# Scalar-engine ordering in the first projection phase of each layer, and vector pipeline drains in the mLSTM convolution

A Trainium2 kernel in raw Bass, reviewed for correctness before it was run.

## The reference

~~~python
import math
import jax, jax.numpy as jnp
from jax import lax
import numpy as np
D_MODEL = 2048
BATCH = 1
SEQ = 256
DEPTH = 2
EPS = 1e-6
NEG = -1e30
F32 = jnp.float32
A_HEADS = 8
A_HEAD_DIM = 128
A_BLOCK = 256
A_TOPK = 3
A_QCHUNK = 64
T5_BUCKETS = 32
T5_MAX_DIST = 128
B_HEADS = 4
B_QK_DIM = 128
B_V_DIM = 256
B_CONV = 4
B_CHUNK = 64
C_HEADS = 8
C_Q_RANK = 512
C_KV_RANK = 256
C_NOPE = 128
C_ROPE = 64
C_V_DIM = 128
C_QBLOCK = 128
ROPE_THETA = 10000.0
A_W = A_HEADS * A_HEAD_DIM
B_QK_W = B_HEADS * B_QK_DIM
B_V_W = B_HEADS * B_V_DIM
C_W = C_HEADS * C_V_DIM
BRANCH_WIDTH = 1024
N_BRANCH = 3
SPLIT_SIZES = (A_W, A_W, A_W, A_W,
               B_QK_W, B_QK_W, B_V_W, B_HEADS, B_HEADS,
               B_V_W, B_V_W,
               C_Q_RANK, C_KV_RANK, C_ROPE, C_W,
               N_BRANCH * D_MODEL)
D_IN = int(sum(SPLIT_SIZES))
SPLIT_POINTS = tuple(int(v) for v in np.cumsum(SPLIT_SIZES)[:-1])
kernel_name = 'hybrid_moba_mlstm_mla_block'
def rmsnorm(x, g):
    xf = x.astype(F32)
    y = xf * lax.rsqrt(jnp.mean(xf * xf, axis=-1, keepdims=True) + EPS)
    return (y * g.astype(F32)).astype(x.dtype)
def to_heads(t, n_heads):
    b, s, w = t.shape
    return t.reshape(b, s, n_heads, w // n_heads).transpose(0, 2, 1, 3)
def from_heads(t):
    b, h, s, d = t.shape
    return t.transpose(0, 2, 1, 3).reshape(b, s, h * d)
def t5_bucket(dist):
    max_exact = T5_BUCKETS // 2
    d = jnp.maximum(dist, 0)
    large = max_exact + (jnp.log(jnp.maximum(d, 1).astype(F32) / max_exact)
                         / math.log(T5_MAX_DIST / max_exact) * (T5_BUCKETS - max_exact)).astype(jnp.int32)
    large = jnp.minimum(large, T5_BUCKETS - 1)
    return jnp.where(d < max_exact, d, large)
def rope(x, pos):
    half = x.shape[-1] // 2
    inv = ROPE_THETA ** (-jnp.arange(half, dtype=F32) / half)
    ang = pos.astype(F32)[:, None] * inv[None, :]
    cos, sin = jnp.cos(ang), jnp.sin(ang)
    x1 = x[..., :half].astype(F32)
    x2 = x[..., half:].astype(F32)
    return jnp.concatenate([x1 * cos - x2 * sin, x1 * sin + x2 * cos], axis=-1).astype(x.dtype)
def causal_conv(x, w, b):
    k = w.shape[0]
    s = x.shape[1]
    xp = jnp.pad(x, ((0, 0), (k - 1, 0), (0, 0)))
    return sum(xp[:, j:j + s] * w[j] for j in range(k)) + b
def moba_attention(q, k, v, t5_table):
    bsz, h, s, hd = q.shape
    nb = -(-s // A_BLOCK)
    pad = nb * A_BLOCK - s
    padw = ((0, 0), (0, 0), (0, pad), (0, 0))
    kb = jnp.pad(k, padw).reshape(bsz, h, nb, A_BLOCK, hd)
    vb = jnp.pad(v, padw).reshape(bsz, h, nb, A_BLOCK, hd)
    k_mean = jnp.mean(kb.astype(F32), axis=3)
    q_block = jnp.arange(s) // A_BLOCK
    gate = jnp.einsum('bhsd,bhnd->bhsn', q.astype(F32), k_mean)
    is_past = jnp.arange(nb)[None, :] < q_block[:, None]
    gate = jnp.where(is_past, gate, NEG)
    n_sel = min(A_TOPK, nb)
    _, sel = lax.top_k(gate, n_sel)
    nc = s // A_QCHUNK
    q_c = q.reshape(bsz, h, nc, A_QCHUNK, hd).transpose(2, 0, 1, 3, 4)
    sel_c = sel.reshape(bsz, h, nc, A_QCHUNK, n_sel).transpose(2, 0, 1, 3, 4)
    bias_table = t5_table.T.astype(F32)
    b_idx = jnp.arange(bsz)[:, None, None, None]
    h_idx = jnp.arange(h)[None, :, None, None]
    offs = jnp.arange(A_BLOCK)
    scale = hd ** -0.5
    def one_chunk(args):
        ci, qq, ss = args
        qpos = ci * A_QCHUNK + jnp.arange(A_QCHUNK)
        own = (ci * A_QCHUNK) // A_BLOCK
        k_sel = kb[b_idx, h_idx, ss]
        v_sel = vb[b_idx, h_idx, ss]
        kpos_sel = ss[..., None] * A_BLOCK + offs
        bias_sel = bias_table[h_idx[..., None], t5_bucket(qpos[:, None, None] - kpos_sel)]
        valid = (jnp.arange(n_sel)[None, :] < (qpos // A_BLOCK)[:, None])[:, :, None]
        s_sel = jnp.einsum('bhqd,bhqnkd->bhqnk', qq, k_sel, preferred_element_type=F32) * scale + bias_sel
        s_sel = jnp.where(valid, s_sel, NEG)
        k_own = lax.dynamic_index_in_dim(kb, own, axis=2, keepdims=False)
        v_own = lax.dynamic_index_in_dim(vb, own, axis=2, keepdims=False)
        dist_own = qpos[:, None] - (own * A_BLOCK + offs)[None, :]
        s_own = (jnp.einsum('bhqd,bhkd->bhqk', qq, k_own, preferred_element_type=F32) * scale
                 + bias_table[:, t5_bucket(dist_own)])
        s_own = jnp.where(dist_own >= 0, s_own, NEG)
        s_all = jnp.concatenate([s_sel.reshape(bsz, h, A_QCHUNK, n_sel * A_BLOCK), s_own], axis=-1)
        p = jax.nn.softmax(s_all, axis=-1)
        p_sel = p[..., :n_sel * A_BLOCK].reshape(bsz, h, A_QCHUNK, n_sel, A_BLOCK).astype(v.dtype)
        p_own = p[..., n_sel * A_BLOCK:].astype(v.dtype)
        return (jnp.einsum('bhqnk,bhqnkd->bhqd', p_sel, v_sel, preferred_element_type=F32)
                + jnp.einsum('bhqk,bhkd->bhqd', p_own, v_own, preferred_element_type=F32))
    out = lax.map(one_chunk, (jnp.arange(nc), q_c, sel_c))
    return out.transpose(1, 2, 0, 3, 4).reshape(bsz, h, s, hd)
def mlstm_chunkwise(q, k, v, i_pre, f_pre):
    bsz, h, s, dk = q.shape
    dv = v.shape[-1]
    L = B_CHUNK
    nc = s // L
    def chunks(t):
        return jnp.moveaxis(t.reshape(bsz, h, nc, L, *t.shape[3:]), 2, 0)
    qc = chunks(q.astype(F32))
    kc = chunks(k.astype(F32) * (dk ** -0.5))
    vc = chunks(v.astype(F32))
    lic = chunks(i_pre.astype(F32))
    lfc = chunks(jax.nn.log_sigmoid(f_pre.astype(F32)))
    causal = jnp.tril(jnp.ones((L, L), dtype=bool))
    def step(carry, xs):
        C, n, m = carry
        qq, kk, vv, li, lf = xs
        b = jnp.cumsum(lf, axis=-1)
        a = b + m[..., None]
        D = jnp.where(causal, b[..., :, None] - b[..., None, :] + li[..., None, :], -jnp.inf)
        m_t = jnp.maximum(a, jnp.max(D, axis=-1))
        w_inter = jnp.exp(a - m_t)
        sc = jnp.einsum('bhld,bhsd->bhls', qq, kk) * jnp.exp(D - m_t[..., None])
        num = (w_inter[..., None] * jnp.einsum('bhld,bhde->bhle', qq, C)
               + jnp.einsum('bhls,bhse->bhle', sc, vv))
        den = w_inter * jnp.einsum('bhld,bhd->bhl', qq, n) + jnp.sum(sc, axis=-1)
        hh = num / jnp.maximum(jnp.abs(den), jnp.exp(-m_t))[..., None]
        b_last = b[..., -1]
        g = b_last[..., None] - b + li
        m_new = jnp.maximum(b_last + m, jnp.max(g, axis=-1))
        decay = jnp.exp(b_last + m - m_new)
        wk = jnp.exp(g - m_new[..., None])[..., None] * kk
        C_new = decay[..., None, None] * C + jnp.einsum('bhsd,bhse->bhde', wk, vv)
        n_new = decay[..., None] * n + jnp.sum(wk, axis=-2)
        return (C_new, n_new, m_new), hh
    init = (jnp.zeros((bsz, h, dk, dv), F32), jnp.zeros((bsz, h, dk), F32), jnp.zeros((bsz, h), F32))
    _, hs = lax.scan(step, init, (qc, kc, vc, lic, lfc))
    return jnp.moveaxis(hs, 0, 2).reshape(bsz, h, s, dv)
def head_layernorm(hh, g):
    t = hh.transpose(0, 2, 1, 3).astype(F32)
    mu = jnp.mean(t, axis=-1, keepdims=True)
    var = jnp.mean(jnp.square(t - mu), axis=-1, keepdims=True)
    t = (t - mu) * lax.rsqrt(var + EPS)
    b, s, h, d = t.shape
    return t.reshape(b, s, h * d) * g.astype(F32)
def causal_block_attention(q, k, v):
    bsz, h, s, dq = q.shape
    nq = s // C_QBLOCK
    qb = q.reshape(bsz, h, nq, C_QBLOCK, dq).transpose(2, 0, 1, 3, 4)
    kpos = jnp.arange(s)
    scale = dq ** -0.5
    def blk(args):
        bi, q_b = args
        qpos = bi * C_QBLOCK + jnp.arange(C_QBLOCK)
        logits = jnp.einsum('bhqd,bhkd->bhqk', q_b, k, preferred_element_type=F32) * scale
        logits = jnp.where(kpos[None, :] <= qpos[:, None], logits, NEG)
        p = jax.nn.softmax(logits, axis=-1).astype(v.dtype)
        return jnp.einsum('bhqk,bhkd->bhqd', p, v, preferred_element_type=F32)
    out = lax.map(blk, (jnp.arange(nq), qb))
    return out.transpose(1, 2, 0, 3, 4).reshape(bsz, h, s, -1)
def mla_attention(cq, ckv, kr, q_norm, kv_norm, w_uq, w_ukv, pos):
    bsz, s, _ = cq.shape
    q = jnp.einsum('bsr,re->bse', rmsnorm(cq, q_norm), w_uq)
    q = q.reshape(bsz, s, C_HEADS, C_NOPE + C_ROPE).transpose(0, 2, 1, 3)
    kv = jnp.einsum('bsr,re->bse', rmsnorm(ckv, kv_norm), w_ukv)
    kv = kv.reshape(bsz, s, C_HEADS, C_NOPE + C_V_DIM).transpose(0, 2, 1, 3)
    q = jnp.concatenate([q[..., :C_NOPE], rope(q[..., C_NOPE:], pos)], axis=-1)
    k_rope = rope(kr[:, None], pos)
    k = jnp.concatenate([kv[..., :C_NOPE], jnp.broadcast_to(k_rope, (bsz, C_HEADS, s, C_ROPE))], axis=-1)
    v = kv[..., C_NOPE:]
    return causal_block_attention(q, k, v)
def setup_inputs(seed: int = 0) -> dict:
    key = jax.random.key(seed)
    ks = jax.random.split(key, 17)
    nrm = jax.random.normal
    return {
        'x': nrm(ks[0], (BATCH, SEQ, D_MODEL), F32),
        'norm_gain': 1.0 + 0.02 * nrm(ks[1], (DEPTH, D_MODEL), F32),
        'w_in': nrm(ks[2], (DEPTH, D_MODEL, D_IN), F32) * D_MODEL ** -0.5,
        't5_table': 0.5 * nrm(ks[3], (T5_BUCKETS, A_HEADS), F32),
        'mlstm_conv_w': nrm(ks[4], (DEPTH, B_CONV, 2 * B_QK_W), F32) * B_CONV ** -0.5,
        'mlstm_conv_b': 0.01 * nrm(ks[5], (DEPTH, 2 * B_QK_W), F32),
        'mlstm_i_bias': 0.1 * nrm(ks[6], (DEPTH, B_HEADS), F32),
        'mlstm_f_bias': jnp.linspace(3.0, 6.0, B_HEADS, dtype=F32)[None, :] + 0.1 * nrm(ks[7], (DEPTH, B_HEADS), F32),
        'mlstm_out_norm': 1.0 + 0.02 * nrm(ks[8], (DEPTH, B_V_W), F32),
        'mla_q_norm': 1.0 + 0.02 * nrm(ks[9], (DEPTH, C_Q_RANK), F32),
        'mla_kv_norm': 1.0 + 0.02 * nrm(ks[10], (DEPTH, C_KV_RANK), F32),
        'mla_w_uq': nrm(ks[11], (DEPTH, C_Q_RANK, C_HEADS * (C_NOPE + C_ROPE)), F32) * C_Q_RANK ** -0.5,
        'mla_w_ukv': nrm(ks[12], (DEPTH, C_KV_RANK, C_HEADS * (C_NOPE + C_V_DIM)), F32) * C_KV_RANK ** -0.5,
        'w_branch': nrm(ks[13], (DEPTH, N_BRANCH, BRANCH_WIDTH, D_MODEL), F32) * BRANCH_WIDTH ** -0.5,
        'w_out': nrm(ks[14], (DEPTH, D_MODEL, D_MODEL), F32) * D_MODEL ** -0.5,
        'final_norm': 1.0 + 0.02 * nrm(ks[15], (D_MODEL,), F32),
    }
def reference(x, norm_gain, w_in, t5_table, mlstm_conv_w, mlstm_conv_b, mlstm_i_bias, mlstm_f_bias,
              mlstm_out_norm, mla_q_norm, mla_kv_norm, mla_w_uq, mla_w_ukv, w_branch, w_out, final_norm):
    bsz, s, _ = x.shape
    pos = jnp.arange(s, dtype=jnp.int32)
    for l in range(DEPTH):
        h = rmsnorm(x, norm_gain[l])
        proj = jnp.einsum('bsd,de->bse', h, w_in[l])
        (qa, ka, va, za, qb, kb, vb, ib, fb, ob, zb, cq, ckv, kr, zc, gt) = jnp.split(proj, SPLIT_POINTS, axis=-1)
        ya = moba_attention(to_heads(qa, A_HEADS), to_heads(ka, A_HEADS), to_heads(va, A_HEADS), t5_table)
        ya = from_heads(ya) * jax.nn.silu(za.astype(F32))
        qk = jax.nn.silu(causal_conv(jnp.concatenate([qb, kb], axis=-1), mlstm_conv_w[l], mlstm_conv_b[l]))
        qb2, kb2 = jnp.split(qk, 2, axis=-1)
        i_pre = (ib + mlstm_i_bias[l]).transpose(0, 2, 1)
        f_pre = (fb + mlstm_f_bias[l]).transpose(0, 2, 1)
        hb = mlstm_chunkwise(to_heads(qb2, B_HEADS), to_heads(kb2, B_HEADS), to_heads(vb, B_HEADS), i_pre, f_pre)
        yb = (head_layernorm(hb, mlstm_out_norm[l]) * jax.nn.sigmoid(ob.astype(F32))
              * jax.nn.silu(zb.astype(F32)))
        hc = mla_attention(cq, ckv, kr, mla_q_norm[l], mla_kv_norm[l], mla_w_uq[l], mla_w_ukv[l], pos)
        yc = from_heads(hc) * jax.nn.silu(zc.astype(F32))
        ys = jnp.stack([ya, yb, yc], axis=2).astype(h.dtype)
        branch = jnp.einsum('bsnw,nwd->bsnd', ys, w_branch[l])
        gates = jax.nn.sigmoid(gt.reshape(bsz, s, N_BRANCH, D_MODEL))
        merged = jnp.sum(gates * branch, axis=2)
        x = (x + jnp.einsum('bsd,de->bse', merged, w_out[l])).astype(x.dtype)
    return rmsnorm(x, final_norm)
_drawn_inputs = setup_inputs
def setup_inputs(seed=0):
    import zlib
    import numpy as np
    out = dict(_drawn_inputs(seed))
    spreads = {}
    factors = {'norm_gain': 4.736,
     'mlstm_conv_b': 39.9,
     'mlstm_i_bias': 200.0,
     'mlstm_out_norm': 8.0,
     'mla_q_norm': 8.0,
     'mla_kv_norm': 8.0,
     'final_norm': 20.748}
    for name, (base, spread) in spreads.items():
        noise = np.random.default_rng([zlib.crc32(name.encode()), seed]).standard_normal(out[name].shape)
        drawn = base * np.exp(spread * noise) if base else spread * noise
        out[name] = __import__('jax').numpy.asarray(drawn.astype(out[name].dtype))
    for name, factor in factors.items():
        out[name] = (out[name] * factor).astype(out[name].dtype)
    return out
~~~

## The kernel before

This version deadlocked:

~~~text
DeadlockException: Deadlock detected!
simulate(): machine quiescent with 15 timeline(s) still parked — deadlock:
  core 0 I-3063: parked on SemWait { wait: SyncWait { sync_type: semaphore, id: 114, ant_name: Some("piece_src"), wait_mode: sem_ge_reg, wait_value: None, wait_reg: Some("Activation_tmp_3060") }, receive_overhead_ns: 4 }
  core 0 I-376: parked on DeviceAcquire { device: Engine { engine: PE, component: WAIT_STAGE }, role: OTHER, parts: DeviceParts { mask: 65535, mode: 0 } }
  core 0 I-376: parked on SemWait { wait: SyncWait { sync_type: semaphore, id: 113, ant_name: Some("acc_free"), wait_mode: sem_ge_reg, wait_value: None, wait_reg: Some("PE_tmp_373") }, receive_overhead_ns: 29 }
  core 0 I-377: parked on DeviceAcquire { device: Engine { engine: PE, component: WAIT_STAGE }, role: OTHER, parts: DeviceParts { mask: 65535, mode: 0 } }
  core 0 I-378: parked on DeviceAcquire { device: Engine { engine: PE, component: WAIT_STAGE }, role: OTHER, parts: DeviceParts { mask: 65535, mode: 0 } }
  core 0 I-379: parked on DeviceAcquire { device: Engine { engine: PE, component: WAIT_STAGE }, role: OTHER, parts: DeviceParts { mask: 65535, mode: 0 } }
  core 0 I-381: parked on DeviceAcquire { device: Engine { engine: PE, component: WAIT_STAGE }, role: OTHER, parts: DeviceParts { mask: 65535, mode: 0 } }
[cut]
~~~

Parts that the change does not touch are left out, as marked.

~~~python
import numpy as np
import concourse.bass as bass
from concourse import mybir
F32, F32R = mybir.dt.float32, mybir.dt.float32r
ALU, ACT, AX = mybir.AluOpType, mybir.ActivationFunctionType, mybir.AxisListType
P = 128
L = 2
S = 256
D = 2048
DT = D // P
EPS = 1e-6
NEG = -1e30
RING = 4
AHEAD = 3
C_A, C_B, C_H, C_U, C_C, C_G, C_M, C_O = 0, 24, 48, 80, 108, 172, 268, 316
CHUNKS = 348
G_A, G_B, G_H, G_U, G_C, G_G, G_M, G_O = 0, 3, 6, 10, 20, 28, 44, 52
WIDTHS = [3] + [4] * 11 + [3] * 4 + [4] * 40
BEFORE = [sum(WIDTHS[:g]) for g in range(len(WIDTHS) + 1)]
EARLY = [BEFORE[g] - g for g in range(len(WIDTHS) + 1)]
STRIPS, EARLIES = BEFORE[-1], EARLY[-1]
TOTAL = L * CHUNKS + RING
FREE = 1
PC_G, PC_N, PC_Q, PC_KV, PC_Y, PC_M = 0, 8, 16, 17, 18, 24
PIECES = 28
EARLY_PIECES = 4
Q_NG, Q_CONV, Q_ON, Q_QN, Q_KVN, Q_IB, Q_FB, NPAR = 0, 16, 56, 64, 68, 70, 71, 72
A_SCALE = 128 ** -0.5
C_SCALE = 192 ** -0.5
B_SCALE = 128 ** -0.5 / 4
LOG1P = [1 / 15, 1 / 13, 1 / 11, 1 / 9, 1 / 7, 1 / 5, 1 / 3]
def build(nc, w, xin, consts, params, table, onehot, out):
    bias_scratch = nc.dram_tensor("bias_scratch", (8, P * 384), F32).ap()
    x_saved_dram = nc.dram_tensor("x_saved_dram", (P, DT * S), F32).ap()
# ... lines 35 to 114 left out
    acc = nc.alloc_psum_tensor("acc", [P, 4, 512], F32)
    ps_s = nc.alloc_psum_tensor("ps_s", [P, 512], F32)
    ps_t = nc.alloc_psum_tensor("ps_t", [P, 512], F32)
    ps_o = nc.alloc_psum_tensor("ps_o", [P, 512], F32)
    ps_g = nc.alloc_psum_tensor("ps_g", [P, 512], F32)
# ... lines 120 to 169 left out
    def _(pe):
        mm = nc.tensor.matmul
        def chunk(c, free, j, operand, k0, begin, end, strips=4):
            slot = j % RING
            pe.wait_ge(split_ready, c + (j + 1))
            for s in range(strips):
                if begin:
                    pe.wait_ge(acc_free, free(s))
                for kk in range(2):
                    mm(acc[:, s, :], w_hi[:, slot, kk, s * P:(s + 1) * P], operand[:, k0 + kk, :],
                       start=begin and kk == 0, stop=False)
                    last = mm(acc[:, s, 0:S], w_lo[:, slot, kk, s * P:(s + 1) * P], operand[:, k0 + kk, 0:S],
                              start=False, stop=end and kk == 1)
                if end and s < strips - 1:
                    last.then_inc(strip_done, 1)
            last.then_inc(chunk_used, 1)
        def after_four(e, group=0):
            return lambda s: e + (4 * group + s + 1)
        def after_layer_group(e0, group):
            def free(s):
                g = max((g for g in range(group) if WIDTHS[g] > s), default=None)
                return e0 + ((s - 4 if g is None else BEFORE[g] + s) + 5)
            return free
# ... lines 193 to 227 left out
        with pe.Fori(0, L) as l:
# ... lines 229 to 231 left out
            for j in range(24):
# ... lines 233 to 235 left out
                chunk(c, after_layer_group(e0, j // 8), j, act, 2 * (j % 8), j % 8 == 0, j % 8 == 7,
                      strips=WIDTHS[j // 8])
                if j == 3:
                    sum_squares(l + 1)
# ... lines 240 to 277 left out
            for j in range(28):
                if j < 16:
                    chunk(c, after_layer_group(e0, G_U + j // 8), j, act, 2 * (j % 8), j % 8 == 0, j % 8 == 7)
                elif j < 24:
                    if j == 16:
                        pe.wait_ge(piece_lo, pieces + PC_Y)
                    chunk(c, after_layer_group(e0, G_U + 2 + (j - 16) // 2), j, cq_act, 2 * (j % 2), j % 2 == 0,
                          j % 2 == 1, strips=3)
                else:
                    chunk(c, after_layer_group(e0, G_U + 6 + j - 24), j, ckv_act, 0, True, True)
# ... lines 288 to 325 left out
                    if j in (8, 14):
                        head_values(h + ((j - 8) // 6 + 1))
            def gate_and_branch(c, e, j):
                if j < 8:
                    chunk(c, after_four(e), j, act, 2 * j, j == 0, j == 7)
                else:
                    chunk(c, after_four(e, 1), j, y_act, 2 * (j - 8), j == 8, j == 11)
            with pe.Fori(0, 2) as n:
                with pe.Fori(0, 4) as i:
                    c = pe.snap(l * CHUNKS + C_G + n * 48 + i * 12)
                    e = pe.snap(l * STRIPS + BEFORE[G_G] + n * 32 + i * 8)
                    h = pe.snap(l * 16 + 8 + n * 4 + i)
                    for j in range(12):
                        if j == 8:
                            pe.wait_ge(piece_lo, pieces + n * 2 + (PC_Y + 2))
                        gate_and_branch(c, e, j)
                        if j == 1:
                            pe.wait_ge(a_staged, l * 8 + n * 4 + i + 1)
                            head_scores([a_in[:, 0]], [a_in[:, 1]], a_in[:, 2])
                        if j == 4:
                            head_transposes(h + 1)
                        if j == 5:
                            head_values(h + 1)
            with pe.Fori(0, 4) as i:
                c = pe.snap(l * CHUNKS + C_M + i * 12)
                e = pe.snap(l * STRIPS + BEFORE[G_M] + i * 8)
                for j in range(12):
                    if j == 8:
                        pe.wait_ge(piece_lo, pieces + (PC_Y + 6))
                    gate_and_branch(c, e, j)
            with pe.Fori(0, 4) as i:
                c = pe.snap(l * CHUNKS + C_O + i * 8)
                e = pe.snap(l * STRIPS + BEFORE[G_O] + 4 * i)
                for j in range(8):
                    if j % 2 == 0:
                        pe.wait_ge(piece_lo, pieces + (PC_M + j // 2 + 1))
                    chunk(c, after_four(e), j, act, 2 * j, j == 0, j == 7)
        sum_squares(L + 1)
    @block.scalar
    def _(a):
        def split_ahead(c, j):
            m = j + AHEAD
            a.wait_ge(raw_in[m % RING], 4 * c + (16 * (m // RING) + 16))
            a.wait_ge(chunk_used, c + j + FREE)
            nc.scalar.activation(w_hi[:, m % RING], raw[:, m % RING], ACT.Copy).then_inc(hi_ready, 1)
        def empty(c, early, j, strips=4):
            for s in range(strips):
                if s < strips - 1:
                    a.wait_ge(strip_done, early + (s + 1))
                else:
                    a.wait_ge(chunk_used, c + (j + 1) + FREE)
                nc.scalar.copy(carry[:, s], acc[:, s, S:2 * S]).then_inc(carry_ready, 1)
        def gate_tanh(e):
            a.wait_ge(acc_free, e + 8)
            nc.scalar.activation(th[:], ev[:], ACT.Tanh, scale=0.5).then_inc(th_ready, 1)
        def piece(dst, src, scale=1.0):
            nc.scalar.activation(dst, src, ACT.Copy, scale=scale).then_inc(piece_hi, 1)
        def head_vt(count, z=None):
            a.wait_ge(h_scores, count)
            if z is not None:
                nc.scalar.activation(z_tanh[:], z, ACT.Tanh, scale=0.5)
            nc.scalar.copy(v_t[:], ps_g[:, 0:S])
        def exps(bias0, bias1, scale, done, sums):
            kw = ({}, {}) if not sums else (dict(accum_out=den[:, 1:2]), dict(accum_out=den[:, 0:1]))
            nc.scalar.activation(probs[:, 0:256], t_log[:, 0:256], ACT.Exp, bias=bias1, scale=scale, **kw[0])
            nc.scalar.activation(probs[:, 256:384], t_log[:, 256:384], ACT.Exp, bias=bias0, scale=scale,
                                 **kw[1]).then_inc(done, 1)
        def head_exp(count):
            a.wait_ge(h_max, count)
            exps(row_max[:, 0:1], row_max[:, 1:2], 1.0, h_exp, True)
        def head_pt(count):
            a.wait_ge(h_pt, count)
            nc.scalar.copy(probs_t[:], ps_t[:, 0:384]).then_inc(h_ptc, 1)
        def two_strips(k):
            return act[:, 2 * k:2 * k + 2, 0:S], (ev, th)[k // 2 % 2][:, 2 * (k % 2):2 * (k % 2) + 2]
        for n in range(AHEAD):
            a.wait_ge(raw_in[n], 16)
            nc.scalar.activation(w_hi[:, n], raw[:, n], ACT.Copy).then_inc(hi_ready, 1)
        for k in range(EARLY_PIECES):
            a.wait_ge(piece_src, k + 1)
            piece(*two_strips(k))
        nc.scalar.activation(x_sq[:], x[:], ACT.Square).then_inc(x_squared, 1)
        with a.Fori(0, L) as l:
            sources = a.snap(l * 18)
            c = a.snap(l * CHUNKS + C_A)
            early = a.snap(l * EARLIES)
            for j in range(24):
                split_ahead(c, j)
                if j < 8 - EARLY_PIECES:
                    k = j + EARLY_PIECES
                    a.wait_ge(piece_src, sources + (k + 1))
                    piece(*two_strips(k))
                if j == 4:
                    a.wait_ge(var_ready, l + 1)
                    nc.scalar.activation(rstd[:], rstd[:], ACT.Sqrt).then_inc(std_ready, 1)
                if 6 <= j < 14:
                    k = j - 6
                    a.wait_ge(piece_src, sources + (8 + k + 1))
                    a.wait_ge(chunk_used, c + (k + 1) + FREE)
                    piece(*two_strips(k))
                if j % 8 == 7:
                    empty(c, early + EARLY[j // 8], j, strips=WIDTHS[j // 8])
                if j == 15:
                    a.wait_ge(f_abs, l + 1)
                    nc.scalar.activation(gi[2][0:4], gi[2][0:4], ACT.Exp, scale=-1.0).then_inc(f_exp, 1)
                if j == 21:
                    a.wait_ge(m_sum, l + 1)
                    nc.scalar.activation(gi[10][0:4], gi[9][0:4], ACT.Exp, scale=-1.0).then_inc(m_exp, 1)
            with a.Fori(0, 3) as i:
                c = a.snap(l * CHUNKS + C_B + i * 8)
                for j in range(8):
                    split_ahead(c, j)
                empty(c, l * EARLIES + EARLY[G_B] + 3 * i, 7)
            with a.Fori(0, 4) as i:
                c = a.snap(l * CHUNKS + C_H + i * 8)
                n = a.snap(l * 4 + i)
                cp = a.snap(i * 10 + Q_CONV)
                for j in range(8):
                    split_ahead(c, j)
                    if j == 0:
                        a.wait_ge(acc_free, l * STRIPS + (BEFORE[G_H] + 4))
                        for s in range(2):
                            last = nc.scalar.activation(
                                qk_conv[:, s], first[:, bass.ds(7 + 4 * s + i, 1), :], ACT.Identity,
                                scale=par[:, bass.ds(cp + (5 * s + 3), 1)], bias=par[:, bass.ds(cp + (5 * s + 4), 1)])
                        last.then_inc(b_tap, 1)
                    if j == 1:
                        a.wait_ge(b_conv, n + 1)
                        nc.scalar.activation(qk_tanh[:], qk_conv[:], ACT.Tanh, scale=0.5).then_inc(b_tanh, 1)
                    if j == 2:
                        a.wait_ge(b_log, n + 1)
                        exps(b_cols[:, 0, bass.ds(i, 1)], b_cols[:, 1, bass.ds(i, 1)], 1.0, b_exp, False)
                    if j == 5:
                        a.wait_ge(b_vt_mm, n + 1)
                        nc.scalar.copy(b_vt[:], ps_g[:].rearrange("p (t s) -> p t s", t=2))
                    if j == 6:
                        a.wait_ge(b_pt, n + 1)
                        nc.scalar.copy(probs_t[:], ps_t[:, 0:384]).then_inc(b_ptc, 1)
                    if j == 7:
                        a.wait_ge(b_den, n + 1)
                        a.wait_ge(b_kept, n + FREE)
                        a.wait_ge(b_pv, n + 1 + FREE)
                        for t in range(2):
                            last = nc.scalar.activation(b_h[:, t], ps_o[:, t * S:(t + 1) * S], ACT.Copy,
                                                        scale=den_inv[:, t:t + 1])
                        last.then_inc(b_hn, 1)
                empty(c, l * EARLIES + EARLY[G_H] + 3 * i, 7)
                gate_tanh(l * STRIPS + BEFORE[G_H] + 4 * i)
            c = a.snap(l * CHUNKS + C_U)
            early = a.snap(l * EARLIES)
            for j in range(28):
                split_ahead(c, j)
                if j < 16 and j % 8 == 7:
                    empty(c, early + EARLY[G_U + j // 8], j)
                    gate_tanh(l * STRIPS + BEFORE[G_U + j // 8])
                if 16 <= j < 24 and j % 2 == 1:
                    empty(c, early + EARLY[G_U + 2 + (j - 16) // 2], j, strips=3)
                if j >= 24:
                    empty(c, early + EARLY[G_U + 6 + j - 24], j)
                if j == 1:
                    a.wait_ge(l_var, l + 1)
                    nc.scalar.activation(c_rstd[:], c_rstd[:], ACT.Sqrt)
                    nc.scalar.activation(b_var[:], b_var[:], ACT.Sqrt).then_inc(l_std, 1)
                if j == 4:
                    a.wait_ge(piece_src, l * 18 + 17)
                    piece(cq_act[:, :, 0:S], ev[:])
                if j == 5:
                    a.wait_ge(piece_src, l * 18 + 18)
                    piece(ckv_act[:, :, 0:S], th[:, 0:2])
            with a.Fori(0, 4) as i:
                c = a.snap(l * CHUNKS + C_C + i * 16)
                early = a.snap(l * EARLIES + EARLY[G_C] + 6 * i)
                n = a.snap(l * 4 + i)
                h = a.snap(l * 16 + 2 * i)
                for j in range(16):
                    split_ahead(c, j)
                    if j % 8 == 7:
                        empty(c, early + 3 * (j // 8), j)
                    if j == 0:
                        a.wait_ge(acc_free, l * STRIPS + (BEFORE[G_C] + 4))
                        a.wait_ge(h_out, h + FREE)
                        nc.scalar.copy(c_in[:, 3:7], lat[:, bass.ds(i, 1), 3:7, :].rearrange("p o n s -> p (o n) s")).then_inc(c_kv_in, 1)
                    for u in range(2):
                        s = 4 + 6 * u
                        if j == s + 1:
                            head_vt(h + (u + 1))
                            head_exp(h + (u + 1))
                        if j == s + 4:
                            head_pt(h + (u + 1))
            with a.Fori(0, 2) as n:
                a.wait_ge(h_out, l * 16 + 8 + FREE)
                a.wait_ge(chunk_used, l * CHUNKS + C_G + n * 48 + FREE)
                for q in range(2):
                    piece(y_act[:, 4 * q:4 * q + 4, 0:S], y_bc[:, n, 4 * q:4 * q + 4, :])
                with a.Fori(0, 4) as i:
                    c = a.snap(l * CHUNKS + C_G + n * 48 + i * 12)
                    early = a.snap(l * EARLIES + EARLY[G_G] + n * 24 + i * 6)
                    h = a.snap(l * 16 + 8 + n * 4 + i)
                    for j in range(12):
                        split_ahead(c, j)
                        if j == 7:
                            empty(c, early, 7)
                            gate_tanh(l * STRIPS + BEFORE[G_G] + n * 32 + i * 8)
                        if j == 11:
                            empty(c, early + 3, 11)
                        if j == 2:
                            head_vt(h + 1, a_in[:, 3])
# ... lines 533 to 539 left out
            def moba_gate_and_branch(i, merging):
                c = a.snap(l * CHUNKS + C_M + i * 12)
                early = a.snap(l * EARLIES + EARLY[G_M] + i * 6)
                for j in range(12):
                    split_ahead(c, j)
                    if j == 7:
                        empty(c, early, 7)
                        gate_tanh(l * STRIPS + BEFORE[G_M] + i * 8)
                    if j == 11:
                        empty(c, early + 3, 11)
                    if merging and 8 <= j < 11:
                        if j == 8:
# ... lines 552 to 563 left out
            def output(i, preparing):
                c = a.snap(l * CHUNKS + C_O + i * 8)
                for j in range(8):
                    split_ahead(c, j)
                    if preparing and 4 <= j < 4 + EARLY_PIECES:
# ... lines 569 to 571 left out
                        piece(*two_strips(k))
                empty(c, l * EARLIES + EARLY[G_O] + 3 * i, 7)
                a.wait_ge(x_added, l * 4 + i + 1)
                nc.scalar.activation(sq_new[:], x[:, bass.ds(4 * i, 4), :], ACT.Square).then_inc(x_squared, 1)
# ... lines 576 to 582 left out
    def _(v):
        V = nc.vector
        def split_ahead(c, j):
            m = (j + AHEAD) % RING
            v.wait_ge(hi_ready, c + (j + AHEAD + 1))
            V.tensor_tensor(w_lo[:, m], raw[:, m], w_hi[:, m].bitcast(F32), ALU.subtract).then_inc(split_ready, 1)
        def empty(e, dst, strips=4, free=None):
            v.drain()
            if free is not None:
                v.wait_ge(*free)
            for s in range(strips):
                v.wait_ge(carry_ready, e + (s + 1))
                V.tensor_tensor(dst(s), acc[:, s:s + 1, 0:S], carry[:, s:s + 1], ALU.add).then_inc(acc_free, 1)
# ... lines 596 to 666 left out
        with v.Fori(0, L) as l:
# ... lines 668 to 671 left out
            for j in range(24):
                if j % 8 == 7:
                    empty(e0 + BEFORE[j // 8], lambda s: first[:, BEFORE[j // 8] + s:BEFORE[j // 8] + s + 1],
                          strips=WIDTHS[j // 8])
                    if j == 7:
                        v.drain()
                        for s in range(3):
                            V.tensor_tensor(first[:, s], first[:, s], rstd[:], ALU.mult)
                split_ahead(c, j)
                if j < 8 - EARLY_PIECES:
                    k = j + EARLY_PIECES
                    v.drain()
                    gained(k, l)
                    v.drain()
                    low(k, pieces + (k + 1))
                if j == 4:
                    v.drain()
                    v.wait_ge(sums_ready, l + 1)
                    V.tensor_scalar(rstd[:], ps_g[:, 0:S], 1.0 / D, EPS, ALU.mult, ALU.add).then_inc(var_ready, 1)
                if j == 5:
                    v.drain()
                    v.wait_ge(std_ready, l + 1)
                    V.reciprocal(rstd[:], rstd[:])
                    v.wait_ge(par_ready, l + 1)
                if 6 <= j < 14:
                    v.drain()
                    normed(j - 6)
                    v.drain()
                    low(j - 6, pieces + (8 + j - 6 + 1))
                if j == 14:
                    v.drain()
                    V.tensor_scalar(f_in, first[96:100, 0], par[96:100, Q_FB:Q_FB + 1], None, ALU.add)
                    V.tensor_scalar(i_in, first[64:68, 0], par[64:68, Q_IB:Q_IB + 1], None, ALU.add)
                    V.memset(one4, 1.0)
                    v.drain()
                    V.scalar_tensor_tensor(e_f, f_in, -1.0, f_in, ALU.mult, ALU.max).then_inc(f_abs, 1)
                if j == 16:
                    v.wait_ge(f_exp, l + 1)
                    V.tensor_scalar(u_f, e_f, 2.0, None, ALU.add)
                    v.drain()
                    V.reciprocal(r_f, u_f)
                    v.drain()
                    V.tensor_tensor(z_f, e_f, r_f, ALU.mult)
                if j == 17:
                    v.drain()
                    V.tensor_tensor(z2, z_f, z_f, ALU.mult)
                    v.drain()
                    V.tensor_scalar(ser, z2, 1 / 17, None, ALU.mult)
                    for coef in LOG1P[:3]:
                        v.drain()
                        V.scalar_tensor_tensor(ser, ser, coef, z2, ALU.add, ALU.mult)
                if j == 18:
                    for coef in LOG1P[3:]:
                        v.drain()
                        V.scalar_tensor_tensor(ser, ser, coef, z2, ALU.add, ALU.mult)
                    v.drain()
                    V.scalar_tensor_tensor(ser, ser, 1.0, z_f, ALU.add, ALU.mult)
                    V.tensor_scalar(u_f, f_in, 0.0, None, ALU.min)
                if j == 19:
                    v.drain()
                    V.scalar_tensor_tensor(r_f, ser, -2.0, u_f, ALU.mult, ALU.add)
                    v.drain()
                    V.tensor_tensor_scan(z2, one4, r_f, 0.0, ALU.mult, ALU.add)
                if j == 20:
                    v.drain()
                    V.tensor_tensor(e_f, i_in, z2, ALU.subtract)
                    v.drain()
                    V.tensor_tensor_scan(z_f, e_f, e_f, 0.0, ALU.max, ALU.max)
                    v.drain()
                    V.tensor_tensor(m_b, z_f, z2, ALU.add).then_inc(m_sum, 1)
                if j == 21:
                    v.drain()
                    V.tensor_scalar(neg_m, z_f, -1.0, None, ALU.mult)
                    V.tensor_tensor(g_diag[0:4], e_f.rearrange("p (o s) -> p o s", o=1).to_broadcast([4, 4, S]),
                                    const[0:4, 0:4].rearrange("p (h o) -> p h o", o=1).to_broadcast([4, 4, S]), ALU.mult)
                    v.wait_ge(m_exp, l + 1)
                    V.memset(stats[:], 0.0).then_inc(g_ready, 1)
                if j == 23:
                    v.wait_ge(g_cols, l + 1)
                    V.tensor_copy(b_cols[:], ps_t[:, 0:16].rearrange("p (n h) -> p n h", n=4))
            with v.Fori(0, 3) as i:
                c = v.snap(l * CHUNKS + C_B + i * 8)
                for j in range(8):
                    if j == 7:
                        empty(l * STRIPS + BEFORE[G_B] + 4 * i, lambda s: first[:, bass.ds(11 + 4 * i + s, 1), :])
                    split_ahead(c, j)
            with v.Fori(0, 4) as i:
                c = v.snap(l * CHUNKS + C_H + i * 8)
                n = v.snap(l * 4 + i)
                cp = v.snap(i * 10 + Q_CONV)
                for j in range(8):
                    if j == 7:
                        empty(l * STRIPS + BEFORE[G_H] + 4 * i, lambda s: ev[:, s:s + 1], free=(gated, l * 6 + i + FREE))
                    split_ahead(c, j)
                    if j == 0:
                        v.wait_ge(b_tap, n + 1)
                        for back in range(1, 4):
                            v.drain()
                            for s in range(2):
                                src = first[:, bass.ds(7 + 4 * s + i, 1), 0:S - back]
                                last = V.scalar_tensor_tensor(
                                    qk_conv[:, s, back:S], src, par[:, bass.ds(cp + (5 * s + 3 - back), 1)],
                                    qk_conv[:, s, back:S], ALU.mult, ALU.add)
                        last.then_inc(b_conv, 1)
                    if j == 2:
                        v.wait_ge(b_tanh, n + 1)
                        V.scalar_tensor_tensor(qk[:], qk_tanh[:], 1.0, qk_conv[:], ALU.add, ALU.mult)
                        v.wait_ge(b_g, n + 1)
                        V.tensor_tensor(t_log[:, 0:256], ps_g[:, 0:256], mask, ALU.add)
                        V.tensor_tensor(t_log[:, 256:384], ps_g[:, 0:128], mask[:, 128:256], ALU.add).then_inc(b_log, 1)
                    if j == 4:
                        v.wait_ge(b_exp, n + 1)
                        v.wait_ge(b_s, n + 1)
                        V.scalar_tensor_tensor(probs[:, 0:256], ps_s[:, 0:256], B_SCALE, probs[:, 0:256],
                                               ALU.mult, ALU.mult, accum_out=den[:, 1:2])
                        V.scalar_tensor_tensor(probs[:, 256:384], ps_s[:, 256:384], B_SCALE, probs[:, 256:384],
                                               ALU.mult, ALU.mult, accum_out=den[:, 0:1]).then_inc(b_sc, 1)
                        v.drain()
                        V.scalar_tensor_tensor(den_inv, den, -1.0, den, ALU.mult, ALU.max)
                        v.drain()
                        V.tensor_tensor(den_inv, den_inv, b_cols[:, 2:4, bass.ds(i, 1)].rearrange("p n o -> p (n o)"),
                                        ALU.max)
                        v.drain()
                        V.reciprocal(den_inv, den_inv).then_inc(b_den, 1)
                    if j == 7:
                        v.wait_ge(b_hn, n + 1)
                        for t in range(2):
                            V.bn_stats(stats[:, t], b_h[:, t])
                        v.drain()
                        for t in range(2):
                            last = V.bn_aggr(mean_var[:, t], stats[:, t])
                        last.then_inc(b_out, 1)
            c = v.snap(l * CHUNKS + C_U)
            def normed_head(b):
                for t in range(2):
                    last = V.tensor_scalar(b_norm[:, t], hb[:, b, t], b_mv[:, b, t, 0:1],
                                           b_var[:, 2 * b + t:2 * b + t + 1], ALU.subtract, ALU.mult)
                last.then_inc(n_in, 1)
            for j in range(28):
                if j < 16 and j % 8 == 7:
                    empty(e0 + BEFORE[G_U + j // 8], lambda s: ev[:, s:s + 1], free=(gated, l * 6 + 4 + j // 8 + FREE))
                if 16 <= j < 24 and j % 2 == 1:
                    p = (j - 16) // 2
                    empty(e0 + BEFORE[G_U + 2 + p], lambda s: lat[:, p, s:s + 1], strips=3, free=(x_saved, 16 * l + 16))
                if j >= 24:
                    empty(e0 + BEFORE[G_U + 6 + j - 24], lambda s: lat[:, j - 24, 3 + s:4 + s])
                split_ahead(c, j)
                if j == 1:
                    v.drain()
                    v.wait_ge(l_sums, l + 1)
                    V.tensor_scalar(c_rstd[:, 0], ps_g[:, 0:S], 1 / 512, EPS, ALU.mult, ALU.add)
                    V.tensor_scalar(c_rstd[:, 1], ps_g[:, S:2 * S], 1 / 256, EPS, ALU.mult, ALU.add)
                    v.wait_ge(b_kept, l * 4 + 4 + FREE)
                    V.tensor_scalar(b_var[:], b_mv[:, :, :, 1:2].rearrange("p b t o -> p (b t o)"), EPS, None,
                                    ALU.add).then_inc(l_var, 1)
                    V.tensor_tensor(z_tanh[:], ps_s[:, 0:S], sin, ALU.mult)
                    V.tensor_tensor(z_gate[:], ps_o[:, 0:S], cos, ALU.mult)
                    v.drain()
                    V.tensor_tensor(kr[:], z_tanh[:], z_gate[:], ALU.add)
                if j == 2:
                    v.drain()
                    v.wait_ge(l_std, l + 1)
                    V.reciprocal(c_rstd[:], c_rstd[:])
                    V.reciprocal(b_var[:], b_var[:])
                    v.drain()
                    V.tensor_scalar(b_var[:], b_var[:], 0.25, None, ALU.mult)
                if j == 3:
                    v.drain()
                    v.wait_ge(gated, l * 6 + 4 + FREE)
                    for s in range(4):
                        last = V.scalar_tensor_tensor(ev[:, s], first[:, 3 + s], par[:, Q_QN + s:Q_QN + s + 1],
                                                      c_rstd[:, 0], ALU.mult, ALU.mult)
                    last.then_inc(piece_src, 1)
                if j == 4:
                    v.drain()
                    for s in range(2):
                        last = V.scalar_tensor_tensor(th[:, s], first[:, 1 + s], par[:, Q_KVN + s:Q_KVN + s + 1],
                                                      c_rstd[:, 1], ALU.mult, ALU.mult)
                    last.then_inc(piece_src, 1)
                    piece(pieces + (PC_Q + 1), cq_act[:, :, S:2 * S], ev[:], cq_act[:, :, 0:S])
                if j == 5:
                    piece(pieces + (PC_KV + 1), ckv_act[:, :, S:2 * S], th[:, 0:2], ckv_act[:, :, 0:S])
                if j == 6:
                    normed_head(0)
                if j in (8, 10, 12, 14):
                    b = (j - 8) // 2
                    v.wait_ge(n_t, l * 4 + (b + 1))
                    for s in range(2):
                        V.scalar_tensor_tensor(y_bc[:, 0, 2 * b + s], ps_t[:, s * S:(s + 1) * S],
                                               par[:, Q_ON + 2 * b + s:Q_ON + 2 * b + s + 1],
                                               y_bc[:, 0, 2 * b + s], ALU.mult, ALU.mult)
                    if b < 3:
                        normed_head(b + 1)
            with v.Fori(0, 4) as i:
# ... lines 866 to 869 left out
                for j in range(16):
                    if j % 8 == 7:
                        empty(l * STRIPS + BEFORE[G_C] + 8 * i + 4 * (j // 8),
                              lambda s: moba[:, bass.ds(2 * i + j // 8, 1), s, :])
                    split_ahead(c, j)
# ... lines 875 to 891 left out
            def gate_and_branch(e, turn, j):
                if j == 7:
                    empty(e, lambda s: ev[:, s:s + 1], free=(merged_done, turn + FREE))
                if j == 11:
                    empty(e + 4, lambda s: ev[:, s:s + 1], free=(th_ready, turn + l * 6 + 7))
            def weight():
                v.drain()
                V.scalar_tensor_tensor(ev[:], th[:], 1.0, ev[:], ALU.add, ALU.mult).then_inc(prod_ready, 1)
            with v.Fori(0, 2) as n:
                for q in range(2):
                    strips = slice(4 * q, 4 * q + 4)
                    piece(pieces + n * 2 + (PC_Y + q + 1), y_act[:, strips, S:2 * S], y_bc[:, n, strips, :],
                          y_act[:, strips, 0:S])
                with v.Fori(0, 4) as i:
                    c = v.snap(l * CHUNKS + C_G + n * 48 + i * 12)
# ... lines 907 to 925 left out
            for q in range(2):
                strips = slice(4 * q, 4 * q + 4)
                piece(pieces + (PC_Y + 4 + q + 1), y_act[:, strips, S:2 * S], moba[:, strips, 3, :], y_act[:, strips, 0:S])
            def merged_low(q):
                strips = slice(4 * q, 4 * q + 4)
                piece(pieces + (PC_M + q + 1), act[:, strips, S:2 * S], merged[:, strips], act[:, strips, 0:S], scale=0.5)
            def moba_gate_and_branch(i, merging):
                c = v.snap(l * CHUNKS + C_M + i * 12)
# ... lines 934 to 947 left out
            def output(i, preparing):
                c = v.snap(l * CHUNKS + C_O + i * 8)
                for j in range(8):
                    if j == 7:
                        empty(l * STRIPS + BEFORE[G_O] + 4 * i, lambda s: ev[:, s:s + 1])
                        v.drain()
                        v.wait_ge(x_back, 16 * l + 16)
                        strips = x[:, bass.ds(4 * i, 4), :]
                        V.tensor_tensor(strips, strips, ev[:], ALU.add).then_inc(x_added, 1)
                    split_ahead(c, j)
                    if preparing and 4 <= j < 4 + EARLY_PIECES:
                        k = j - 4
                        if k == 0:
                            v.drain()
                            for early in range(EARLY_PIECES):
                                gained(early, l + 1)
                            v.drain()
                        low(k, pieces + (PIECES + k + 1))
# ... lines 966 to 980 left out
    def _(g):
        G = nc.gpsimd
# ... lines 983 to 1097 left out
def kernel(**inputs):
# ... lines 1099 to 1101 left out
    consts, onehot = _constants()
    def strips(vec):
        return vec.reshape(-1, P).T
    par = np.zeros((P, L * NPAR + DT), np.float32)
    for l in range(L):
        q = par[:, l * NPAR:(l + 1) * NPAR]
        q[:, Q_NG:Q_NG + 16] = strips(f["norm_gain"][l])
        for b in range(4):
            for s in range(2):
# ... lines 1111 to 1113 left out
                q[:, at + 4] = f["mlstm_conv_b"][l][ch]
        q[:, Q_ON:Q_ON + 8] = strips(f["mlstm_out_norm"][l])
        q[:, Q_QN:Q_QN + 4] = strips(f["mla_q_norm"][l])
        q[:, Q_KVN:Q_KVN + 2] = strips(f["mla_kv_norm"][l])
        q[64:68, Q_IB] = f["mlstm_i_bias"][l]
        q[96:100, Q_FB] = f["mlstm_f_bias"][l]
    par[:, L * NPAR:] = strips(f["final_norm"])
    arrays = {
        "w": _stream(f["w_in"], f["mla_w_uq"], f["mla_w_ukv"], f["w_branch"], f["w_out"]),
# ... lines 1123 to 1129 left out
    args = [nc.dram_tensor(k, a.shape, F32, kind="ExternalInput").ap() for k, a in arrays.items()]
    args.append(nc.dram_tensor("out_t", (P, DT, S), F32, kind="ExternalOutput").ap())
# ... lines 1132 to 1135 left out
~~~

## The change

The change lets the first projection group of a layer be evacuated from PSUM before the scalar engine turns to the next normalised activation piece, so that scalar and vector reach the group boundary in the same order. It also removes a vector drain ahead of the first back tap of the causal convolution, because the wait on `b_tap` already orders that tap's inputs. The arithmetic stays as it was.

~~~diff
--- before.py
+++ after.py
@@ -417,15 +417,15 @@
                     piece(*two_strips(k))
                 if j == 4:
                     a.wait_ge(var_ready, l + 1)
                     nc.scalar.activation(rstd[:], rstd[:], ACT.Sqrt).then_inc(std_ready, 1)
+                if j % 8 == 7:
+                    empty(c, early + EARLY[j // 8], j, strips=WIDTHS[j // 8])
                 if 6 <= j < 14:
                     k = j - 6
                     a.wait_ge(piece_src, sources + (8 + k + 1))
                     a.wait_ge(chunk_used, c + (k + 1) + FREE)
                     piece(*two_strips(k))
-                if j % 8 == 7:
-                    empty(c, early + EARLY[j // 8], j, strips=WIDTHS[j // 8])
                 if j == 15:
                     a.wait_ge(f_abs, l + 1)
                     nc.scalar.activation(gi[2][0:4], gi[2][0:4], ACT.Exp, scale=-1.0).then_inc(f_exp, 1)
                 if j == 21:
@@ -765,9 +765,10 @@
                     split_ahead(c, j)
                     if j == 0:
                         v.wait_ge(b_tap, n + 1)
                         for back in range(1, 4):
-                            v.drain()
+                            if back > 1:
+                                v.drain()
                             for s in range(2):
                                 src = first[:, bass.ds(7 + 4 * s + i, 1), 0:S - back]
                                 last = V.scalar_tensor_tensor(
                                     qk_conv[:, s, back:S], src, par[:, bass.ds(cp + (5 * s + 3 - back), 1)],
~~~

## The check

The check is the build for the chip, then a run in the instruction-level simulator with its race detector on. The run must end, and the outputs must be finite and agree with the reference within bounds. The ways it can end:

A. it passes
B. a data race: two accesses to the same memory (SBUF, PSUM or DRAM) that nothing orders, a PSUM bank conflict among them
C. a semaphore race: a wait that different increments can meet, or an increment or clear that is not ordered with a wait and can change what the wait sees
D. deadlock or hang: instructions wait on each other for ever, whether the build finds the cycle, the simulator stops, or the run times out
E. NaN or inf turns up in an output or on the way
F. wrong values: finite, but they differ from the reference by more than the check allows
G. a read of memory that was never written or still holds another tile's data, or an access out of bounds
H. the build refuses the kernel: no space, an operand or instruction that the hardware rules do not allow, or a check of the builder such as low-precision accumulation
I. the chip stops the program with an error

## The review, before the run

**The old cycle.** The moved block and `if 6 <= j < 14` coincide only at j = 7, since 15 and 23 lie outside the range. Before the change, scalar at j = 7 waited for `piece_src >= sources + 10`. Vector gives that count in `normed(1)`, after its own `empty(...)`, which waits on `carry_ready`. Scalar raises `carry_ready` only in the `empty` that stood behind the piece. The report matches: scalar is parked on `piece_src` and PE on `acc_free`.

**New order at j = 7.**
- Scalar runs `split_ahead(c, 7)`, which needs chunks 0 to 6 used. It then runs `empty` with 3 strips, then piece 1.
- `empty` needs only PE's chunk 7. Chunk 7 needs `split_ready` c+8, from vector's j = 4. It also needs low piece 7, which vector makes at j = 3 (k = j + 4).
- Vector then gets three `carry_ready` counts, rescales `first[:, 0:3]`, splits chunk 10 (`hi_ready` c+11, already given) and runs `normed(1)`.
- That meets scalar's `sources + 10`. `low(1)` follows the piece. No wait points back.

**Chunks after it.** PE's chunk 8 waits for `acc_free` at e0+5, e0+6 and e0+7, and at e0+4 for the strip that group 0 does not use. With four initial credits, three group-0 evacuations give e0+7. Scalar's j = 9 split needs chunk 8 used, and nothing in chunk 8 depends on scalar's j = 9. At j = 15 `empty` still precedes the `Exp` block, as before.

**Buffers around the move.**
- `act`: piece 1 overwrites strips 2 and 3 after `a.wait_ge(chunk_used, c + (k + 1) + FREE)`. `empty` has just waited for the larger count c+9.
- `ev`/`th`: `normed(k)` reuses the source of piece k−4, which vector's own `low` consumed after `piece_hi`.
- `acc`/`carry`: each strip is one 2 KiB bank. Vector reads strip s only after `carry_ready` for s, so the two engines do not meet in a bank. The next scalar write to `carry` follows PE's `acc_free` wait and its completion count.
- The `first` rescale runs after a drain and with `rstd` complete. Its result is read at j = 14 after another drain.

**The removed drain.** The Trainium skill's page "VectorE: DVE Perf Modes" warns that program order alone does not make a same-engine read-after-write safe, so every input of the back = 1 tap needs an ordering.
- `qk_conv`: scalar writes both strips by `ACT.Identity`, and `last.then_inc(b_tap, 1)` follows. Vector waits for `b_tap >= n + 1`.
- `first`: indices 7..10 come from layer group 2 and 11..14 from the first `C_B` trip. Vector wrote both, and each write increments `acc_free`. Scalar waits for `l * STRIPS + (BEFORE[G_H] + 4)`, every evacuation before H plus the four credits, before it raises `b_tap`. The chain vector, `acc_free`, scalar, `b_tap`, vector closes the read-after-write.
- `par`: covered by the earlier `par_ready` wait.
- Between the previous trip's taps and this one, vector writes neither `first` nor `qk_conv`.
- The two back = 1 instructions touch different `s`. Drains remain before back = 2 and back = 3, where the chain through `qk_conv` is real.
- Scalar's rewrite of `qk_conv` on the next trip follows its `b_log` wait. Vector signals that after reading `qk_conv` for `qk`.

**Counts.** No increment was added or removed. `piece_src` still gets 8 + 8 + 2 = 18 per layer and `gated` 4 + 2 = 6. The chunk bases are multiples of 4, so `4 * c` remains the right `raw_in` offset.

**Shapes and numerics.** No operand, dtype or value changes. Taps are added in the same order.

**Least trust.** The earlier run stopped in the first layer's group 0, so it says nothing about what follows. PE's waits in the first phase and the consumers of `first[:, 0:3]` on other engines are not shown. `acc_free` rises before the `rstd` rescale, so a consumer that waits only for group 0's counts would race with it. The visible uses wait for later events. The order of scalar and vector in the H, U and output phases shows no similar inversion.

Chances: A 77%, B 8%, C 2%, D 6%, E 1%, F 3%, G 1%, H 1%, I 1%.

Forecast: A

## The result

The version passed the check.

## Why

**What the earlier try decides.** In the earlier version scalar at j = 7 ran, in code order, `split_ahead(c, j)`, then piece 1, then `empty(...)`. Vector at j = 7 ran `empty(...)`, then the `rstd` rescale, `split_ahead(c, j)` and `normed(j - 6)`.

Scalar waited at `a.wait_ge(piece_src, sources + (8 + k + 1))` for sources + 10, which comes from vector's `normed(1)`. Vector had stopped earlier in its own order, at `v.wait_ge(carry_ready, e + (s + 1))`. Scalar raises that count only in the `empty` behind its wait. PE then waited on `acc_free`, which vector's `empty` raises. The report names `piece_src` and `acc_free`. Its visible part does not show vector's own wait, so that link rests on the code.

**Why the new order ends.** Scalar's `empty` now needs only PE's chunk 7. That chunk needs `split_ready` c + 8, given at vector's j = 4, and low piece 7, made at vector's j = 3. The three copies release vector. Its split waits for `hi_ready` c + 11, which scalar gave before `empty`. Vector then reaches `normed(1)`, and scalar's wait for sources + 10 is met. Chunk 8 waits for `acc_free` up to e0 + 7, which is four credits plus three evacuations.

**Where the same shape is harmless.**
- In the H loop scalar still has `a.wait_ge(b_den, n + 1)` before its `empty` at j = 7. Vector raises `b_den` at j = 4, before its own `empty`.
- In the output phase, when `preparing` is set, scalar has a piece at j = 7 before `empty`; the lines just ahead of that piece are left out. Vector prepares all four sources at j = 4, in `for early in range(EARLY_PIECES):`.

Raising `b_den`, or a source that scalar waits for there, only after vector's `empty` at j = 7 would close the same kind of cycle (not run).

**The removed drain.** The back = 1 tap reads `qk_conv`, which scalar wrote before `last.then_inc(b_tap, 1)`, and vector waits on `b_tap`.

It also reads `first` at indices 7 to 14, which vector itself wrote. These are covered once 15 evacuations have completed, a count of 19 with the four credits. Scalar waits for `l * STRIPS + (BEFORE[G_H] + 4)`, which is 27 in layer 0, before it raises `b_tap`. The chain from vector's evacuations through `acc_free` and scalar's `b_tap` back to vector therefore orders the read, with eight evacuations to spare.

The drains at back = 2 and back = 3 remain. Each of those taps reads what the tap before it wrote to `qk_conv`, and no semaphore stands between them. Dropping them as well would leave that chain to program order alone (not run).

**Reuse.** Scalar's next write of `qk_conv` follows its `b_log` wait, and vector gives `b_log` after reading `qk_conv` for `qk`. Piece 1 overwrites strips of `act` that chunk 1 read. It asks for `chunk_used` c + 3, and `empty` has just seen c + 9. The next scalar write to `carry` follows PE matmuls that waited for `acc_free`, which vector raises on the instruction that reads `carry`.

**What is not settled.** Both edits entered one run. The pass shows that they hold together, but not what the removed drain saves. The reorder alone was not run. The removed vector drain waits on its own engine only, so its removal is not what freed the cycle. The earlier run ended early, so the rest of the program is supported by the single passing run.

## On a chip

The pass is that of one simulated run with the simulator's own arithmetic, and nothing shown was run on a chip. The place to watch is the back = 1 tap: the Trainium skill's page "VectorE: DVE Perf Modes" says a semaphore makes a same-engine read-after-write safe where the pipeline flush alone does not, and here, by the code, the `acc_free` and `b_tap` chain supplies it.

## The review in hindsight

The forecast was right. The deciding step was laying scalar's and vector's code orders at j = 7 side by side and finding that scalar's new `empty` depends only on PE's chunk 7, which in turn depends on work vector did at j = 3 and j = 4. For the drain, the deciding step was following vector's writes of `first` through `acc_free` and `b_tap` rather than trusting program order.

One real weakness is the sentence "The order of scalar and vector in the H, U and output phases shows no similar inversion." It gives no lines or counts, although the H and output phases also place a scalar wait or piece before `empty` at j = 7. They do not close this cycle, because `b_den` and the four early sources are raised at vector's j = 4, before its `empty`. That could have been written down, and it would have supported lowering the 6% left for deadlock.

## What to carry to other kernels

When two engines each run an evacuation and a hand-over in the same step, write both code orders side by side and check that every signal waited for before the evacuation is raised before the other engine's matching evacuation. A wait placed ahead of an evacuation closes a cycle if its signal comes from behind the other engine's evacuation and that evacuation waits for this one; if the signal comes from an earlier step, check what that step itself waits for. Before dropping a drain, list each input and output of the instructions up to the next drain and name the semaphore chain or the earlier drain that orders it, including memory the same engine wrote; keep the drain where there is neither.
